# A change to a kernel

A Trainium2 kernel in raw Bass. Each change is traced through the code before it is run; then its result is given, and at the end why.

## The inputs

From the reference program:

~~~python
D_MODEL = 1024
BATCH = 1
SEQ = 1024
DEPTH = 2
DEC_BATCH = 8
DEC_SEQ = 4
PAST_LEN = 256
PAGE_SIZE = 128
N_META = 16
N_A_LAYERS = DEPTH // 2
N_B_LAYERS = DEPTH - N_A_LAYERS
CONV_WIDTH = 3
N_HEADS = 16
HEAD_DIM = D_MODEL // N_HEADS
ATTN_DIM = N_HEADS * HEAD_DIM
D_FF = 4 * D_MODEL
Q_BLOCK = 128
RMS_EPS = 1e-6
FORGET_BIAS = 3.0
NEG_INF = -1e30
kernel_name = "yoco_shortconv_fox_decoder_step"
_drawn_inputs = setup_inputs
def setup_inputs(seed: int = 0) -> dict:
    key = jax.random.key(seed)
    ks = jax.random.split(key, 26)
    f32 = jnp.float32
    n_pages = PAST_LEN // PAGE_SIZE
    n_used = DEC_BATCH * n_pages
    n_pool = (5 * n_used + 3) // 4
    def nrm(k, shape, scale):
        return scale * jax.random.normal(k, shape, f32)
    return {
        "x_prompt": nrm(ks[0], (BATCH, SEQ, D_MODEL), 1.0),
        "x_sample": nrm(ks[1], (DEC_BATCH, DEC_SEQ, D_MODEL), 1.0),
        "cache_k": nrm(ks[2], (n_pool, PAGE_SIZE, N_HEADS, HEAD_DIM), 1.0),
        "cache_v": nrm(ks[3], (n_pool, PAGE_SIZE, N_HEADS, HEAD_DIM), 1.0),
        "cache_logf": jax.nn.log_sigmoid(FORGET_BIAS + nrm(ks[4], (n_pool, PAGE_SIZE, N_HEADS), 1.0)),
        "state_conv": nrm(ks[5], (N_A_LAYERS, DEC_BATCH, CONV_WIDTH - 1, D_MODEL), 1.0),
        "page_table": jax.random.permutation(ks[6], n_pool)[:n_used].reshape(DEC_BATCH, n_pages).astype(jnp.int32),
        "meta_tokens": nrm(ks[7], (N_META, D_MODEL), 1.0),
        "norm_mix": 1.0 + nrm(ks[8], (DEPTH, D_MODEL), 0.02),
        "norm_mlp": 1.0 + nrm(ks[9], (DEPTH, D_MODEL), 0.02),
        "conv_w_in": nrm(ks[10], (N_A_LAYERS, D_MODEL, 3 * D_MODEL), D_MODEL ** -0.5),
        "conv_w": nrm(ks[11], (N_A_LAYERS, CONV_WIDTH, D_MODEL), CONV_WIDTH ** -0.5),
        "conv_w_out": nrm(ks[12], (N_A_LAYERS, D_MODEL, D_MODEL), D_MODEL ** -0.5),
        "norm_kv": 1.0 + nrm(ks[13], (D_MODEL,), 0.02),
        "w_kv": nrm(ks[14], (D_MODEL, 2 * ATTN_DIM), D_MODEL ** -0.5),
        "k_norm": 1.0 + nrm(ks[15], (HEAD_DIM,), 0.02),
        "w_f": nrm(ks[16], (D_MODEL, N_HEADS), 0.5 * D_MODEL ** -0.5),
        "b_f": FORGET_BIAS + nrm(ks[17], (N_HEADS,), 0.1),
        "w_q": nrm(ks[18], (N_B_LAYERS, D_MODEL, ATTN_DIM), D_MODEL ** -0.5),
        "q_norm": 1.0 + nrm(ks[19], (N_B_LAYERS, HEAD_DIM), 0.02),
        "w_o": nrm(ks[20], (N_B_LAYERS, ATTN_DIM, D_MODEL), ATTN_DIM ** -0.5),
        "mlp_w1": nrm(ks[21], (DEPTH, D_MODEL, D_FF), D_MODEL ** -0.5),
        "mlp_w2": nrm(ks[22], (DEPTH, D_FF, D_MODEL), D_FF ** -0.5),
    }
def setup_inputs(seed=0):
    import zlib
    import numpy as np
    out = dict(_drawn_inputs(seed))
    spreads = {}
    factors = {'norm_mlp': 2.736, 'norm_kv': 2.733, 'k_norm': 8.193, 'q_norm': 8.0, 'cache_logf': 16.632}
    for name, (base, spread) in spreads.items():
        noise = np.random.default_rng([zlib.crc32(name.encode()), seed]).standard_normal(out[name].shape)
        drawn = base * np.exp(spread * noise) if base else spread * noise
        out[name] = __import__('jax').numpy.asarray(drawn.astype(out[name].dtype))
    for name, factor in factors.items():
        out[name] = (out[name] * factor).astype(out[name].dtype)
    return out
~~~

## The kernel

This version passes the check below. Parts that the changes do not touch are left out, as marked.

~~~python
from contextlib import ExitStack
import numpy as np
import concourse.bass as bass
from concourse import mybir
F32 = mybir.dt.float32
F32R = mybir.dt.float32r
I32 = mybir.dt.int32
ALU = mybir.AluOpType
ACT = mybir.ActivationFunctionType
P = 128
D = 1024
KC = D // P
# ... lines 13 to 17 left out
TOK = NPR + NS
G = 3
GW = 358
T = G * GW
# ... lines 22 to 33 left out
U_F = [U_OUT + KC]
U_K = U_F[0] + 2
U_V = U_K + KC
U_Q = U_V + KC
U_O = U_Q + KC
U_OS = U_O + KC
U_F.append(U_OS + KC)
N_UNITS = U_F[1] + 2
HALF = TOK // 2
QW = HALF // 2
FFB = 2 * P
NQ = 4 * D // FFB - 1
PRODUCTS = ((0, "A11", "B11"), (1, "S1", "T1"), (2, "A12", "B21"), (3, "S2", "T2"), (0, "S3", "T3"), (2, "A22", "T4"),
            (3, "S4", "B22"))
NPROD = len(PRODUCTS)
# ... lines 49 to 62 stand in the diff
def role_slots(first, moves):
    out = [first]
    for _ in range(NGR - 1):
        out.append({role: out[-1][old] for role, old in moves.items()})
    return out
H_SLOT = role_slots({"A": 0, "B": 1, "C": 2, "D": 4, "G": 5, "F": 3, "E": 9, "X": 7}, H_FROM)
H_HI = (6, 8)
W_SLOT = role_slots({"A": 2, "C": 3, "D": 4, "B": 5, "G": 8, "F": 9, "E": 10, "X": 6}, W_FROM)
W_HI = (0, 1)
SECOND = [[(n, m) for n in range(NP2) for m in range(4)] for _ in range(2)]
SECOND[1][4 * (NP2 - 2):] = [(NP2 - 2, 0), (NP2 - 2, 1), (NP2 - 1, 0), (NP2 - 2, 2), (NP2 - 1, 1), (NP2 - 2, 3), (NP2 - 1, 2),
# ... lines 74 to 81 stand in the diff
    return m if l == 0 or n < NP2 - 2 else m % 3
PAIRS2 = [[pair_at(l, n, m) for n, m in SECOND[l]] for l in range(2)]
Y_TILES = [(0, t) for t in range(9)] + [(1, t) for t in (5, 6, 7, 8, 0, 1, 2, 3, 4)]
Y_WITH = {N2 - 7: (0, 1), N2 - 6: (2, 3), N2 - 5: (4, 5), N2 - 4: (6, 7, 8), N2 - 2: (9, 10)}
Y_TAIL = range(11, 18)
G_MIX = [0, KC]
G_MLP = [2 * KC, 3 * KC]
G_KV = 4 * KC
G_CONV = 5 * KC
G_KN = G_CONV + CW * KC
G_QN = G_KN + 1
N_VEC = G_QN + 1
SPLITS = [G_MIX[0], G_MLP[0], G_KV, G_MIX[1], G_MLP[1]]
SPLIT_AT = [0, 1, 2, 3, 4]
F_SPLIT, F_NORM = [1, 4], [1, 3]
# ... lines 97 to 133 left out
USES = ["M", (1, 0, 144), (2, 0, 272), (3, 0, 400), (4, 16, 528), (5, 0, 512), (5, 512, 656), (6, 0, 512), (6, 512, 784),
        "A", (7, 0, 512), "B", (7, 512, 912), (8, 16, 528), (8, 528, NPR), "C"]
FIRST_KEYS = (4, 8)
NUSE = len(USES)
SHIFTS = {"A": range(0, 4), "B": range(4, 7), "C": range(7, NT)}
REDS = [0 if x in SHIFTS else 2 if x == "M" else 1 for x in USES]
N_RED, N_SH = sum(REDS), len(SHIFTS)
JOIN_AT = {3: "A", 8: "B", 14: "C"}
# ... lines 142 to 144 left out
SHIFT_AT = {4: "A", 5: "B"}
# ... lines 146 to 155 left out
def trunk(nc, a, out):
    ctx = ExitStack()
    with ctx:
# ... lines 159 to 166 left out
        ACC, _ = place("acc", [P, KC, T])
        hid0 = at[0]
        HH, hid1 = place("hid_hi", [P, KC, T], F32R)
        HL, _ = place("hid_lo", [P, KC, T], F32R)
# ... lines 171 to 185 left out
        QS, _ = place("q_all", [P, KC, T], offset=hid1)
        IN, _ = place("tokens_in", [P, NT, D], offset=hid0)
# ... lines 188 to 190 left out
        WL, _ = place("w_lo", [P, 2, KC, P], F32R)
        IDR, _ = place("ident", [P, P], F32R)
# ... lines 193 to 195 left out
        MASK, _ = place("mask", [P, P], F32R, offset=ones0)
# ... lines 197 to 201 left out
        LF, _ = place("gate_logits", [NH, T])
        CST, cst1 = place("conv_states", [P, KC, DB * (CW - 1)], offset=lf0)
        UL, _ = place("conv_last", [P, KC, (DB + 1) * (CW - 1)], offset=cst1)
        VIN, _ = place("vectors_in", [N_VEC, P], offset=lf0 + 1088)
        att0 = at[0]
        XH, _ = place("x_hi", [P, KC, T], F32R)
        XL, _ = place("x_lo", [P, KC, T], F32R)
        R, _ = place("rms_inv", [P, T])
# ... lines 210 to 218 left out
        TRI, _ = place("token_rms_inv", [P, NT], offset=o)
        ot0 = at[0]
        OT, _ = place("out_tiles", [P, NT, P])
# ... lines 222 to 228 left out
        STI, _ = place("states_in", [DB * (CW - 1), D], offset=kw0)
        CO, _ = place("conv_out", [(DB + 1) * (CW - 1), D], offset=kw0)
        YO, _ = place("y_out", [P, NT, D], offset=att0)
        WFR, o = place("wf_raw", [P, KC, NH], offset=kwe)
        WFX, o = place("wf_hi_lo", [P, KC, 3 * NH], F32R, offset=o)
        BF, _ = place("b_f", [NH, 1], offset=att1)
# ... lines 235 to 239 left out
        def block_of(x, k0, n0):
            return x[:, k0:k0 + KC // 2, n0:n0 + HALF]
        XOH, XOL, XOF = {}, {}, {}
        for n, k0, n0 in ((0, 0, 0), (2, KC // 2, 0), (5, 0, HALF), (6, KC // 2, HALF)):
            XOH[n], XOL[n] = block_of(XH, k0, n0), block_of(XL, k0, n0)
        o = hid0
        for n in (1, 3, 4):
            name = PRODUCTS[n][2]
            XOH[n], o = place(f"x_{name}_hi", [P, KC // 2, HALF], F32R, offset=o)
            XOF[n], _ = place(f"x_{name}_f32", [P, KC // 2, HALF], offset=o)
            XOL[n], o = place(f"x_{name}_lo", [P, KC // 2, HALF], F32R, offset=o)
# ... lines 251 to 253 left out
        XOF[5], o = place("x_t4_f32", [P, KC // 2, HALF], offset=tail0)
        assert o <= hid1 + 4 * KC * T
        HP, HPL = both("unit_hidden", [P, UNIT_TILES, TOK], hp0)
        W2P, W2PL = both("unit_w2", [P, UNIT_TILES, D], tail0)
        HPH, o = place("unit_hidden_hi", [P, UNIT_TILES, TOK], F32R, offset=hid0)
        W2PH, o = place("unit_w2_hi", [P, UNIT_TILES, D], F32R, offset=o)
        assert o <= hid0 + 16 * HALF * 2
        hs, ws = 4 * 4 * HALF, 4 * 4 * 512
# ... lines 262 to 264 left out
        HS, HS_R = zip(*[both(f"h_op{i}", [P, 4, HALF], x) for i, x in enumerate(H_AT)])
        U, o = place("u_sum", [P, 4, HALF], offset=t20 + hs)
# ... lines 267 to 270 left out
        WS, WS_R = zip(*[both(f"w_op{i}", [P, 4, 512], x) for i, x in enumerate(W_AT)])
        W_HI0, _ = place("w_op_first_hi", [P, 4, 512], F32R, offset=H_AT[7])
        h_rows = [nc.dram_tensor(f"h_rows{l}", [4 * D, TOK], F32, kind="Internal").ap() for l in range(2)]
# ... lines 274 to 276 left out
        RAWA = {x: quarter(f"raw_{x}", raw0 + wq * n, F32) for n, x in enumerate(("a11", "a12", "a21", "a22"))}
# ... lines 278 to 284 left out
        UB = [T1[:, 0:HALF], T1[:, HALF:TOK], place("u_third", [P, HALF], offset=kw0 + 2 * wq)[0][:, :]]
        U3, U2 = T2[:, 0:HALF], T2[:, HALF:TOK]
        slot = 4 * T + (-4 * T) % 32
        Z, ZN, ZE, ZU = (place(n, [NH, T], offset=hid1 + slot * m)[0]
                         for m, n in enumerate(("gate_z", "gate_neg", "gate_exp", "gate_exp1")))
        LFX, _ = place("gate_logits_lo", [NH, T], offset=hid1 + slot * 2)
        LT, _ = place("logf_tiles", [P, NT, NH], offset=hid1 + slot * 5)
        MASKF, _ = place("mask_f32", [P, P], offset=hid1 + slot * 5 + 1024)
# ... lines 293 to 302 left out
        kh_rows, kl_rows, qh_rows, ql_rows = (nc.dram_tensor(x, [D, NPR], F32, kind="Internal").ap()
# ... lines 304 to 332 left out
        VPG = put("v_page", [P, NPAGE, D])
        KTH = put("k_t_hi", [P, KC, KEYS], F32R)
        KTL = put("k_t_lo", [P, KC, KEYS], F32R)
        VPH = put("v_page_hi", [P, NPAGE, D], F32R)
        VN, _ = place("v_new", [3 * NS, D], offset=decode_end[0])
        VPL = put("v_page_lo", [P, NPAGE, D], F32R)
        VD = put("v_new_hi_hi_lo", [3 * NS, D], F32R)
        SX = put("d_cross", [HQ, KEYS])
        MBX = put("mask_and_cross", [HQ, KEYS])
        OD = put("d_out", [HQ, D])
# ... lines 343 to 360 left out
        MW, _ = place("mask_wide", [HQ, NH, DQ], offset=heads0 + 128)
        put, early = areas(att1 - 4 * (2 * NPAGE * D + DB * NPAGE * NH))
        assert early[0] >= max(late_end[0], prompt_end[0]), (early[0], late_end[0], prompt_end[0])
        KPG = put("k_page", [P, 2, NPAGE, D])
# ... lines 365 to 387 left out
        m_done, m1_kept, m_read = sem("m_done"), sem("m1_kept"), sem("m_read")
        u_fin, hf_done = sem("u_fin"), sem("hf_done")
        h_out = [sem(f"h_out{i}") for i in range(3)]
        second_hi, second_lo = sem("second_hi"), sem("second_lo")
        down_done, down_read = sem("down_done"), sem("down_read")
        w_in, h_in = dict(zip("ABCD", in_loaded[1:5])), dict(zip("BCD", in_loaded[5:8]), A=in_loaded[8])
        h_sum, w_sum = sem("h_sum"), sem("w_sum")
# ... lines 395 to 467 left out
        def unit(c, i=0, stride=2, hi=XH, lo=XL, ready=None, mid=None, groups=range(G), bank=lambda s, g: G * s + g,
# ... lines 469 to 472 left out
            for k in range(KC):
# ... lines 474 to 477 left out
                for n, (w, x) in enumerate(((WH, hi), (WH, lo), (WL, hi))):
# ... lines 479 to 486 left out
        def residual_hi(split, m):
            act.activation(XH[:, m], ACC[:, m], ACT.Copy,
                           scale=vecs[:, bass.ds(SPLITS[split] + m, 1)]).then_inc(x_hi, 1)
        def residual_lo(split, m):
            dve.wait_ge(x_hi, 8 * SPLIT_AT[split] + m + 1)
            dve.scalar_tensor_tensor(XL[:, m], ACC[:, m], vecs[:, bass.ds(SPLITS[split] + m, 1)],
# ... lines 493 to 520 left out
        def rms_column_root(s):
# ... lines 522 to 524 left out
            act.activation(TRI2[:, 0:NT - 1], sums[:, 0:NT - 1], ACT.Sqrt, scale=1.0 / D, bias=epst[:, 0:1])\
               .then_inc(t_root, 1)
            act.activation(TRI2[0:LAST, NT - 1:NT], sums[0:LAST, NT - 1:NT], ACT.Sqrt, scale=1.0 / D,
# ... lines 528 to 577 left out
        def pair(p):
            return PS[:, 2 * p:2 * p + 2, 0:QW]
        def two(x):
            return x.rearrange("p (g w) -> p g w", g=2)
        def half(x, h):
            return x[:, HALF * h:HALF * h + HALF]
        def flat(x):
            return x[:, :, :].rearrange("p k c -> p (k c)")
        def load_a(w, Q, b, i):
            for j, to in enumerate((("a11", "a12"), ("a21", "a22"))[i]):
                sp.dma_start(RAWA[to][:, :, :], w.rearrange("(k p) n -> p k n", p=P)[:, 4 * j:4 * j + 4,
                             bass.ds(FFB * b + P * i, P)]).then_inc(a_loaded[i], 16)
        def a_round(B, n):
            if n == 0 or n == 2:
                act.wait_ge(a_loaded[0], 32 * B + 32)
            elif n == 1 or n == 3:
# ... lines 594 to 603 left out
        def a_sums(B, x):
            a11, a12, a21, a22 = (flat(RAWA[q]) for q in ("a11", "a12", "a21", "a22"))
            if x == 1:
                dve.wait_ge(a_loaded[1], 32 * B + 32)
                dve.tensor_tensor(flat(S1F), a21, a22, ALU.add).then_inc(a_sum, 1)
            elif x == 2:
# ... lines 610 to 612 left out
            elif x == 3:
                dve.wait_ge(a_sum, 4 * B + 2)
                dve.tensor_tensor(flat(S2F), a21, a22, ALU.add).then_inc(a_sum, 1)
# ... lines 616 to 618 left out
        def product(Q, n, l=0, first=False):
# ... lines 620 to 622 left out
            elif n > 4:
                pe.wait_ge(m_read, NREAD * Q + n - 4)
            elif not first:
                pe.wait_ge(m_read, NREAD * Q + (-4, -2, -1, 0)[n])
            elif n == 3:
# ... lines 628 to 633 left out
            for k in range(KC // 2):
                for j, (w, x) in enumerate(((SH[n], XOH[n]), (SH[n], XOL[n]), (SL[n], XOH[n]))):
# ... lines 636 to 641 left out
        def plain_downs(l):
            pe.wait_ge(second_lo, NLO * l + 2)
            for i, (m, h) in enumerate(PLAIN):
                p = i % 4
                if i < 4:
                    pe.wait_ge(m_read, NREAD * (NQ * l + NQ - 1) + PLAIN_READ[i])
                else:
                    pe.wait_ge(down_read, NDOWN * l + i - 3)
                for k in range(UNIT_TILES):
                    for j, (w, x) in enumerate(((W2PH, HPH), (W2PH, HPL), (W2PL, HPH))):
                        for g in range(2):
                            a = HALF * h + QW * g
                            mm = pe.matmul(PS[:, 2 * p + g, 0:QW], w[:, k, P * m:P * m + P], x[:, k, a:a + QW],
                                           start=(k == 0 and j == 0), stop=(k == UNIT_TILES - 1 and j == 2))
                mm.then_inc(down_done, 1)
        def second_at(l, n, m):
            return NDOWN * l + len(PLAIN) + SECOND[l].index((n, m)) + 1
        def steps_done(l, n):
            return NDOWN * l + len(PLAIN) + 4 * (n + 1)
        def h_op(n):
            g, s = divmod(n, STEPS)
            return HS_R[H_HI[n % 2]], HS_R[H_SLOT[g][H_ROLE[s]]]
        def w_op(n):
            g, s = divmod(n, STEPS)
            return W_HI0 if n == 0 else WS_R[W_HI[n % 2]], WS_R[W_SLOT[g][W_ROLE[s]]]
        def second_product(l, i):
            n, m = SECOND[l][i]
# ... lines 669 to 674 stand in the diff
            else:
                pe.wait_ge(down_read, NDOWN * l + 12 + p + 1)
            (hh, hl), (wh, wl) = h_op(n), w_op(n)
            for k in range(tiles):
                for j, (w, x) in enumerate(((wh, hh), (wh, hl), (wl, hh))):
                    for g in range(2):
                        mm = pe.matmul(PS[:, 2 * p + g, 0:QW], w[:, k, P * m:P * m + P], x[:, k, QW * g:QW * g + QW],
                                       start=(k == 0 and j == 0), stop=(k == tiles - 1 and j == 2))
            mm.then_inc(down_done, 1)
        def h_flat(tile, n):
            return tile[:, 0:GROUP[n // STEPS] // 2, :].rearrange("p k c -> p (k c)")
        def op_hi(l, n, to, raw):
            if n > 1:
                act.wait_ge(down_done, steps_done(l, n - 2))
            act.activation(h_flat(to, n), h_flat(raw, n), ACT.Copy).then_inc(second_hi, 1)
        def weight_op_hi(l, n):
            g, role = n // STEPS, W_ROLE[n % STEPS]
            if n == 0:
                act.wait_ge(m_done, NPROD * NQ * (l + 1))
            elif n < 3:
                act.wait_ge(down_done, NDOWN * l + len(PLAIN))
            if role in "ABD":
                act.wait_ge(w_in[role], weights_in(l, g, role))
            else:
                act.wait_ge(w_sum, weight_sums(l, g, MADE_BY[role]))
            op_hi(l, n, w_op(n)[0], WS[W_SLOT[g][role]])
        def hidden_op_hi(l, n):
            g, role = n // STEPS, H_ROLE[n % STEPS]
            if n == 1:
                act.wait_ge(h_out[0], 32 * NQ * (l + 1))
                act.wait_ge(h_out[1], 16 * NQ * (l + 1))
            if role in "ABD":
                act.wait_ge(h_in[role], hidden_in(l, g, role))
            else:
                act.wait_ge(h_sum, hidden_sums(l, g, MADE_BY[role]))
            op_hi(l, n, h_op(n)[0], HS[H_SLOT[g][role]])
        def op_lo(n, pieces, raw):
# ... lines 712 to 723 stand in the diff
            return H_IN[role] + 16 * (NGR * l + g + 1)
        def weights_in(l, g, role):
            return W_IN[role] + 16 * (NGR * l + g + 1 + ((l + 1) if role == "A" else 0))
        def hidden_sums(l, g, x):
            return 4 * (NGR * l + g) + x
        def weight_sums(l, g, x):
            return NSUM * l + KC // 2 + 4 * g + x
        def hidden_sum(l, g, x):
            t = {role: h_flat(HS[H_SLOT[g][role]], STEPS * g) for role in "ABCDEFG"}
            if x > 1:
                dve.wait_ge(h_sum, hidden_sums(l, g, x - 1))
            if x == 1:
                dve.wait_ge(h_in["C"], hidden_in(l, g, "C"))
                dve.wait_ge(h_in["A"], hidden_in(l, g, "A"))
                to, p, q = "E", "C", "A"
            elif x == 2:
                dve.wait_ge(h_in["D"], hidden_in(l, g, "D"))
                to, p, q = "C", "C", "D"
            elif x == 3:
                if g:
                    dve.wait_ge(down_done, steps_done(l, STEPS * (g - 1) + 4))
                to, p, q = "F", "A", "C"
            else:
                dve.wait_ge(h_in["B"], hidden_in(l, g, "B"))
                if g:
                    dve.wait_ge(down_done, steps_done(l, STEPS * (g - 1) + 5))
                to, p, q = "G", "B", "F"
            dve.tensor_tensor(t[to], t[p], t[q], ALU.subtract).then_inc(h_sum, 1)
        def weight_sum(l, g, x):
            t = {role: h_flat(WS[W_SLOT[g][role]], STEPS * g) for role in "ABCDEFG"}
            if x > 1:
                dve.wait_ge(w_sum, weight_sums(l, g, x - 1))
            if x == 1:
                dve.wait_ge(w_in["C"], weights_in(l, g, "C"))
                dve.wait_ge(w_in["D"], weights_in(l, g, "D"))
                to, p, q, op = "E", "C", "D", ALU.add
            elif x == 2:
                dve.wait_ge(w_in["A"], weights_in(l, g, "A"))
                to, p, q, op = "C", "C", "A", ALU.subtract
            elif x == 3:
                if g:
                    dve.wait_ge(down_done, steps_done(l, STEPS * (g - 1) + 4))
                to, p, q, op = "F", "C", "D", ALU.add
            else:
                dve.wait_ge(w_in["B"], weights_in(l, g, "B"))
                if g:
                    dve.wait_ge(down_done, steps_done(l, STEPS * (g - 1) + 5))
                to, p, q, op = "G", "B", "F", ALU.subtract
            dve.tensor_tensor(t[to], t[p], t[q], op).then_inc(w_sum, 1)
# ... lines 773 to 791 stand in the diff
            x = two(half(ACC[:, m], h))
            dve.tensor_tensor(x, pair(i % 4), x, ALU.add).then_inc(down_read, 1)
        def mlp_pool(l):
            pool.wait_ge(unit_done, U_F[l])
# ... lines 796 to 805 stand in the diff
        QUARTERS = ((0, 0), (1, 1), (1, 0), (0, 1))
        USLOT = (0, 1, 0, 2)
        def hidden_square(B, q):
            act.wait_ge(u_fin, 4 * B + q + 1)
            act.activation(UB[USLOT[q]], UB[USLOT[q]], ACT.Square).then_inc(hf_done, 1)
        def relu_scaled(B, q):
            h = QUARTERS[q][1]
            dve.wait_ge(m_read, NREAD * B + (1, 4, 6, 7)[q])
            dve.scalar_tensor_tensor(UB[USLOT[q]], UB[USLOT[q]], 0.0, half(R, h), ALU.max, ALU.mult).then_inc(u_fin, 1)
        READS = (("c11", 3, 2), ("u2", 4, 3), ("u3", 5, 0), ("c22", 5, 1), ("u4", 5, 1), ("c21", 6, 2), ("c12", 7, 3))
        NREAD = len(READS)
        def u_sum(B, x):
            name, product_no, p = READS[x - 1]
            dve.wait_ge(m_done, NPROD * B + product_no)
            if x < 3:
                dve.wait_ge(m1_kept, B + 1)
                if x == 2:
                    dve.wait_ge(m_read, NREAD * B + 1)
                other = U2
            else:
                dve.wait_ge(m_read, NREAD * B + x - (1 if x < 6 else 2))
                other = U2 if x in (3, 5, 7) else U3
            if name == "c11":
                ge(dve, h_out[0], 32 * B)
            elif name == "c21":
                ge(dve, h_out[0], 32 * B + 16)
            elif name == "c22":
                ge(dve, h_out[1], 16 * B)
            elif name == "c12":
                ge(dve, h_out[2], 16 * B)
            to = {"c11": UB[0], "u2": U2, "u3": U3, "c22": UB[1], "u4": U2, "c21": UB[0], "c12": UB[2]}[name]
            dve.tensor_tensor(two(to), pair(p), two(other), ALU.add).then_inc(m_read, 1)
# ... lines 838 to 855 left out
        def max_logits(h, u):
# ... lines 857 to 871 left out
            elif x == "M":
                for j, i in enumerate(FIRST_KEYS):
# ... lines 874 to 884 left out
        def reduce_max(h, u):
            _, hh = head(h)
            x, bank, axis = USES[u], bank_of(h, u), mybir.AxisListType.X
# ... lines 888 to 896 left out
            else:
                i, a, b = x
                to = NMX[:, i - 1, 1 + a // 512:2 + a // 512]
                if b == max_rows(i)[0] + P:
# ... lines 901 to 903 left out
                    dve.tensor_tensor_reduce(out=MASKED_ROW[n][:, 0:b - a], in0=PS[:, bank, 0:b - a],
                                             in1=WIDE_MASK[n][:, 512 - (b - a):512], scale=1.0, scalar=-3e38,
                                             op0=ALU.add, op1=ALU.max, accum_out=to).then_inc(red_done, 1)
# ... lines 907 to 923 left out
        def logits(t):
# ... lines 925 to 934 left out
            for c, j, q0, w, keys, bank, col in GROUPS[g]:
# ... lines 936 to 944 left out
                elif diagonal and not paired:
# ... lines 946 to 992 left out
        def weigh_values(t, uses=()):
# ... lines 994 to 1000 left out
            for c, j, q0, n, keys, bank, col in GROUPS[g]:
# ... lines 1002 to 1013 left out
                for use in uses[k:] if done else uses[k:k + 1]:
                    if isinstance(use, int):
                        late_norm(use)
                    elif use:
# ... lines 1018 to 1099 left out
        def d_max(b):
# ... lines 1101 to 1105 left out
            dve.tensor_tensor(MBX[:, :], MBC[:, :], SX[:, :], ALU.add).then_inc(dx_done, 1)
            dve.wait_ge(dx_done, 2 * b + 2)
            dve.tensor_tensor_reduce(out=SD[:, 0:KEYS], in0=PS[0:HQ, D_ROWS, 0:KEYS], in1=MBX[:, :], scale=-SCALE,
                                     scalar=3e38, op0=ALU.add, op1=ALU.min, accum_out=DST[:, 0, c:c + 1])\
# ... lines 1110 to 1181 left out
        def d_output(b):
            act.wait_ge(do_done, b + 1)
            w = HQ + 2 * DQ
            for hh in range(2):
                for m0, m1 in ((0, KC - 1), (KC - 1, KC)):
                    half = slice(HD * hh, HD * hh + HD)
                    src = PS[half, D_TURN, w * m0 + DQ * hh:w * (m1 - 1) + DQ * hh + DQ] if m1 - m0 == 1 else \
                        PS[half, D_TURN, DQ * hh:DQ * hh + w * (KC - 1)].rearrange("p (m x) -> p m x", x=w)[:, :, 0:DQ]
                    to = QS[half, m0, NPR + DQ * b:NPR + DQ * b + DQ] if m1 - m0 == 1 else \
                        QS[half, m0:m1, NPR + DQ * b:NPR + DQ * b + DQ]
# ... lines 1192 to 1209 left out
        def staged_free(eng, n):
            if n == 2 * KC - 1:
                eng.wait_ge(st_kept[0], 32 * KC)
            elif n < 2 * KC - 2:
# ... lines 1214 to 1380 left out
        def attention_scalar(square, root, inverse, stage_hi):
# ... lines 1382 to 1384 left out
            keep_shift(0, "C")
            exp_logits(1)
            for t in range(2, NG * HEADS):
# ... lines 1388 to 1394 left out
                if 0 < h < HEADS - 1 and g == 0:
                    keep_shift(h, "C")
                elif h == HEADS - 2 and g == NG - 1:
                    keep_shift(h + 1, "C")
# ... lines 1399 to 1582 left out
        def mask_rows():
            dve.wait_ge(d_const, 11)
            dve.tensor_reduce(M4[:, :], MW[:, :, :].rearrange("r h j -> r j h"), mybir.AxisListType.X, ALU.add)\
# ... lines 1586 to 1589 left out
        def past_scan(seqs):
            dve.wait_ge(past_kept, 6)
            for b in seqs:
                dve.tensor_tensor_scan(CS[:, b], heads1[0:NH, 0:1].bitcast(F32).to_broadcast([NH, KEYS]), CS[:, b],
                                       0.0, ALU.mult, ALU.add).then_inc(d_sums, 1)
        def add_prompt(n):
            dve.wait_ge(unit_done, U_O + n + 1)
            s = n % 2
            dve.tensor_tensor(banks(ACC[:, n])[:, 0:2], PS[:, 2 * s:2 * s + 2, 0:GW], banks(ACC[:, n])[:, 0:2], ALU.add)\
# ... lines 1599 to 1660 left out
                pe.wait_ge(lp_loaded, 16 * DB * NPAGE)
                pe.wait_ge(red_done, N_RED * HEADS)
                pe.wait_ge(nm_kept, N_SH * HEADS)
            ge(pe, past_kept, g - 1)
            for x in range(4):
                mm = pe.transpose(PS[0:NH, 4 + g % 2, P * x:P * x + P], LPG[:, 4 * g + x], ident[:, :])
            mm.then_inc(past_done, 1)
        def o_ready(k):
            pe.wait_ge(o_lo, k + 1)
        def sample_ready(k):
            if k == 0:
                pe.wait_ge(rest_lo, KC + 1)
        def turn_y(j):
            c, t = Y_TILES[j]
            tok, rows = sides(t)
# ... lines 1676 to 1683 stand in the diff
            mm.then_inc(aux_done, 1)
        def turn_y_with(i):
            for j in Y_WITH.get(i, ()):
                turn_y(j)
        def y_scalar():
            for j, (c, t) in enumerate(Y_TILES):
                rows, n = sides(t)[1], AX_Y + j
                act.wait_ge(aux_done, n + 1)
                act.activation(YO[0:rows, t, 512 * c:512 * c + 512], PS[0:rows, 6 + n % 2, :], ACT.Copy)\
                   .then_inc(aux_read, 1)
        def store_y():
            y, ys = out["y_prompt"][0], out["y_sample"].rearrange("b t d -> (b t) d")
            for j, (c, t) in enumerate(Y_TILES):
                f = slice(512 * c, 512 * c + 512)
# ... lines 1698 to 1700 left out
                elif t < NT - 1:
# ... lines 1702 to 1713 left out
        def _(sync):
# ... lines 1715 to 1722 left out
            def mixer(i):
                for m2 in range(2):
                    for j in range(3):
                        load_unit(a["conv_w_in"][0], 0, MIX_COL[j] * D + P * m2 + 2 * P * i,
# ... lines 1727 to 1738 left out
            def store_hidden(l, b, q):
                k, h = QUARTERS[q]
                sp.wait_ge(hf_done, 4 * b + (4 * (NQ * l - 1) + q + 1))
                rows = h_rows[l].rearrange("(b k p) n -> b k p n", k=2, p=P)[bass.ds(b, 1), k]
                sp.dma_start(rows.rearrange("b p n -> (b p) n")[:, HALF * h:HALF * h + HALF], UB[USLOT[q]])\
                  .then_inc(h_out[USLOT[q]], 16)
            def load_hidden_op(l, g, role):
                tiles = GROUP[g] // 2
                t0, h = GROUP_AT[g] + tiles * (role in "BD"), int(role in "CD")
                last = NQ * l + (GROUP_AT[g] + GROUP[g] - UNIT_TILES) // 2
                if role == "A":
                    sp.wait_ge(h_out[0], 32 * last)
                    sp.wait_ge(h_out[1], 16 * last)
                    sp.wait_ge(h_out[2], 16 * last)
                sp.dma_start(HS[H_SLOT[g][role]][:, 0:tiles, :],
                             h_rows[l].rearrange("(k p) n -> p k n", p=P)[:, t0:t0 + tiles, HALF * h:HALF * h + HALF])\
                  .then_inc(h_in[role], 16)
            def load_weight_op(l, g, role):
                tiles = GROUP[g] // 2
# ... lines 1758 to 1761 left out
            def mlp(l):
# ... lines 1763 to 1765 left out
                for i in range(2):
                    sp.wait_ge(w_lo, U_F[l] + i + 1)
                    load_a(w1, NQ * l, 1, i)
                sp.wait_ge(xo_lo, 16 * l + 16)
                sp.dma_start(W2P[:, :, :], w2.rearrange("(k p) n -> p k n", p=P)[:, 0:UNIT_TILES, :]).then_inc(w_in["A"], 16)
                with sp.Fori(1, NQ) as b:
                    sp.wait_ge(m_done, NPROD * b + (NPROD * NQ * l - 4))
                    load_a(w1, NQ * l + b, b + 1, 0)
                    sp.wait_ge(a_lo, NPROD * b + (NPROD * NQ * l - 1))
                    load_a(w1, NQ * l + b, b + 1, 1)
                    for q in range(4):
                        store_hidden(l, b, q)
                store_hidden(l, NQ, 0)
                sp.wait_ge(m_done, NPROD * (NQ * l + NQ - 1) + 4)
                load_weight_op(l, 0, "A")
                load_weight_op(l, 0, "C")
                sp.wait_ge(m_done, NPROD * (NQ * l + NQ - 1) + 5)
                load_weight_op(l, 0, "D")
                load_weight_op(l, 0, "B")
                store_hidden(l, NQ, 1)
                store_hidden(l, NQ, 2)
                sp.wait_ge(m_done, NPROD * NQ * (l + 1))
                for role in "ACD":
                    load_hidden_op(l, 0, role)
                store_hidden(l, NQ, 3)
                load_hidden_op(l, 0, "B")
                for g in range(1, NGR):
                    for s, role in enumerate(LOAD_ORDER):
                        sp.wait_ge(down_done, steps_done(l, STEPS * (g - 1) + s))
# ... lines 1795 to 1808 left out
            sp.wait_ge(down_done, steps_done(0, STEPS * (NGR - 1) - 1))
            for n in range(2 * KC):
                load_unit(a["w_kv"], 0, P * n, U_K + n)
                if n == 1:
                    sp.wait_ge(down_read, NDOWN)
# ... lines 1814 to 1833 left out
        def _(gpsimd):
# ... lines 1835 to 1838 left out
            pool.memset(ACC[:, :, TOK:T], 0.0).then_inc(const_ready, 1)
# ... lines 1840 to 1843 left out
        def _(scalar):
# ... lines 1845 to 1855 left out
            for t in range(NT):
# ... lines 1857 to 1863 left out
                for c in range(2):
                    n = ax_in(t, c)
                    act.wait_ge(aux_done, n + 1)
                    act.activation(ACC[:, 4 * c:4 * c + 4, tok:tok + rows],
# ... lines 1868 to 1877 left out
            act.activation(TRI[:, :], TSQ[:, :], ACT.Sqrt, scale=1.0 / D, bias=epst[:, 0:1]).then_inc(t_root, 1)
# ... lines 1879 to 1898 left out
            def norm_squares(l, m):
                s = F_NORM[l]
                if m == 0:
                    act.activation(T2[:, 0:T], ACC[:, m], ACT.Square).then_inc(x_ssq, 1)
                else:
                    act.wait_ge(x_ssq, KC * (s - 1) + m)
                    act.activation(T1[:, :], ACC[:, m], ACT.Square).then_inc(x_sq, 1)
            def f_hidden(l, k):
                act.wait_ge(unit_read, U_F[l] + k + 1)
                act.activation(HP[:, k], T1[:, 0:TOK], ACT.Square).then_inc(second_hi, 1)
            def plain_hidden_hi(l):
                act.wait_ge(m_done, NPROD * (NQ * l + NQ - 1) + 2)
                act.wait_ge(second_hi, NHI * l + 2)
                act.activation(HPH[:, :, :], HP[:, :, :], ACT.Copy).then_inc(second_hi, 1)
            def plain_weight_hi(l):
                act.wait_ge(w_in["A"], W_IN["A"] + 16 * (NGR * l + l + 1))
                act.activation(W2PH[:, :, :], W2P[:, :, :], ACT.Copy).then_inc(second_hi, 1)
# ... lines 1916 to 1936 left out
            def mlp(l):
                s, Q0 = F_NORM[l], NQ * l
                rms_split_hi(s)
                act.wait_ge(unit_done, U_F[l])
                for k in range(4):
                    act.activation(XOF[4][:, k], half(ACC[:, 4 + k], 1), ACT.Copy, scale=gain(l, 4 + k)).then_inc(xo_f32, 1)
                for k in range(4):
                    act.wait_ge(w_sum, NSUM * l + k + 1)
# ... lines 1945 to 1954 left out
                a_round(Q0, 1)
                rms_rows(AX_ST[s] + 1)
                f_hidden(l, 0)
                act.wait_ge(unit_done, U_F[l] + 2)
                a_round(Q0, 2)
                a_round(Q0, 3)
                for k in range(4):
                    act.wait_ge(xo_sum, 12 * l + 8 + k + 1)
                    act.activation(XOH[5][:, k], XOF[5][:, k], ACT.Copy).then_inc(xo_hi, 1)
                f_hidden(l, 1)
                keep_m1(Q0)
                with act.Fori(Q0, Q0 + NQ - 1) as Q:
                    block(Q)
                block(Q0 + NQ - 1, l)
# ... lines 1969 to 1974 stand in the diff
                residual_hi(1, m)
                norm_squares(0, m)
            mlp(0)
            round_unit(U_K)
# ... lines 1979 to 1985 stand in the diff
            act.activation(T2[:, 0:T], ACC[:, 0], ACT.Square).then_inc(x_ssq, 1)
            def gate_logits(g):
                act.wait_ge(aux_done, AX_F + g + 1)
                b, c = 6 + (AX_F + g) % 2, slice(g * GW, (g + 1) * GW)
                act.activation(LF[:, c], PS[0:NH, b, 0:GW], ACT.Copy).then_inc(gate_hi, 1)
                act.activation(LFX[:, c], PS[2 * NH:3 * NH, b, 0:GW], ACT.Copy).then_inc(aux_read, 1)
            for m in range(1, KC):
                ge(act, x_ssq, 8 + m - 1)
                act.activation(KW[:, m % 2], ACC[:, m], ACT.Square).then_inc(x_sq, 1)
                if m >= KC - 2:
                    gate_logits(m - KC + 2)
            rms_split_hi(2)
            gate_logits(2)
            def head_square(u0, n, part):
# ... lines 2000 to 2095 left out
            for n in range(KC - 1):
# ... lines 2097 to 2100 left out
                if n == 5:
                    keep_shift(0, "A")
# ... lines 2103 to 2113 left out
        def _(vector):
# ... lines 2115 to 2123 left out
            def token_squares(t):
# ... lines 2125 to 2127 left out
                dve.tensor_tensor_reduce(out=T1[0:rows, 0:D], in0=IN[0:rows, t], in1=IN[0:rows, t], scale=1.0,
                                         scalar=0.0, op0=ALU.mult, op1=ALU.add, accum_out=TSQ[0:rows, t:t + 1])\
# ... lines 2130 to 2134 left out
            for m in range(1, KC):
# ... lines 2136 to 2138 left out
                elif m == 5:
# ... lines 2140 to 2151 left out
            def mixer(i, first=False):
                for m2 in range(2):
# ... lines 2154 to 2172 left out
                    for j in range(CW):
# ... lines 2174 to 2177 left out
                        for to, x in src:
                            if j == 0:
                                dve.tensor_scalar(to, x, tap, None, ALU.mult).then_inc(conv_step, 1)
                            else:
                                dve.scalar_tensor_tensor(to, x, tap, to, ALU.mult, ALU.add)\
# ... lines 2183 to 2192 left out
            def add_residual(c, i, m):
                u = c + 2 * i
                dve.wait_ge(unit_done, u + 1)
                dve.tensor_tensor(banks(ACC[:, m]), result(c), banks(ACC[:, m]), ALU.add).then_inc(unit_read, 1)
            def add_squares(f, m):
                dve.wait_ge(x_sq, (KC - 1) * f + m)
                dve.wait_ge(x_ssq, KC * f + m)
                dve.tensor_tensor(T2[:, 0:T], T2[:, 0:T], KW[:, m % 2], ALU.add).then_inc(x_ssq, 1)
            def gain(l, m):
                return vecs[:, SPLITS[F_SPLIT[l]] + m:SPLITS[F_SPLIT[l]] + m + 1]
            def norm_sum(l, m):
# ... lines 2204 to 2206 left out
                dve.tensor_tensor(T2[:, 0:T], T2[:, 0:T], T1[:, :], ALU.add).then_inc(x_ssq, 1)
# ... lines 2208 to 2211 left out
            def x_third(l, k):
                dve.wait_ge(xo_f32, 4 * l + k + 1)
                dve.scalar_tensor_tensor(XOF[4][:, k], half(ACC[:, k], 1), gain(l, k), XOF[4][:, k], ALU.mult, ALU.subtract)\
                   .then_inc(xo_sum, 1)
            def x_second(l, k):
                dve.wait_ge(xo_sum, 12 * l + k + 1)
                dve.scalar_tensor_tensor(XOF[3][:, k], half(ACC[:, k], 0), gain(l, k), XOF[4][:, k], ALU.mult, ALU.subtract)\
                   .then_inc(xo_sum, 1)
            def x_fourth(l, k):
                dve.wait_ge(xo_sum, 12 * l + 4 + k + 1)
                dve.scalar_tensor_tensor(XOF[5][:, k], half(ACC[:, 4 + k], 0), gain(l, 4 + k), XOF[3][:, k], ALU.mult,
                                         ALU.subtract).then_inc(xo_sum, 1)
            def x_sum_lo(l, i, n, k):
# ... lines 2225 to 2227 left out
                elif n == 3:
                    dve.wait_ge(xo_sum, 12 * l + 8 + k + 1)
                dve.tensor_tensor(XOL[n][:, k], XOF[n][:, k], XOH[n][:, k].bitcast(F32), ALU.subtract).then_inc(xo_lo, 1)
            def f_relu(l, k):
# ... lines 2232 to 2235 left out
                else:
                    dve.wait_ge(second_hi, NHI * l + 1)
                dve.scalar_tensor_tensor(banks(T1[:, :]), result(U_F[l] + k), 0.0, banks(R[:, :]), ALU.max, ALU.mult)\
                   .then_inc(unit_read, 1)
            def plain_hidden_lo(l):
                dve.wait_ge(second_hi, NHI * l + 3)
                dve.tensor_tensor(HPL[:, :, :], HP[:, :, :], HPH[:, :, :].bitcast(F32), ALU.subtract).then_inc(second_lo, 1)
            def plain_weight_lo(l):
                dve.wait_ge(second_hi, NHI * l + 4)
# ... lines 2245 to 2274 left out
            def mlp(l, with_last=None):
                s, Q0 = F_NORM[l], NQ * l
# ... lines 2277 to 2298 left out
                f_relu(l, 0)
                a_cut(Q0, 1)
                for k in range(4):
                    x_sum_lo(l, 2, 4, k)
                f_relu(l, 1)
                a_sums(Q0, 3)
                a_sums(Q0, 4)
                a_cut(Q0, 2)
                a_cut(Q0, 3)
                for k in range(4):
                    x_sum_lo(l, 3, 5, k)
                dve.wait_ge(second_hi, NHI * l + 2)
                block(Q0, first=True)
                with dve.Fori(Q0 + 1, Q0 + NQ - 1) as Q:
                    block(Q)
# ... lines 2314 to 2341 stand in the diff
                cut_unit(U_OUT + m + 2)
                add_residual(U_OUT + m, 0, m)
                if m > 1:
                    norm_sum(0, m - 1)
                residual_lo(1, m)
            norm_sum(0, KC - 1)
            def keys_split(n, m):
                if n == NP2 - 2 and m in (1, 2):
                    cut_unit(U_K + m - 1)
                if n == NP2 - 2 and m == 3:
                    residual_lo(2, 0)
                if n == NP2 - 1:
                    residual_lo(2, m + 1 if m < 3 else 4)
            mlp(0, keys_split)
            dve.memset(R[:, TOK:T], 1.0).then_inc(t_ssq, 1)
# ... lines 2357 to 2410 left out
            dve.tensor_tensor(LF[:, :], LF[:, :], LFX[:, :], ALU.add).then_inc(gate_lo, 1)
# ... lines 2412 to 2414 left out
            dve.tensor_scalar(Z[:, :], Z[:, :], BF[:, 0:1], None, ALU.add).then_inc(gate_step, 1)
# ... lines 2416 to 2418 left out
            dve.tensor_scalar(ZU[:, :], ZE[:, :], 1.0, None, ALU.add).then_inc(gate_step, 1)
# ... lines 2420 to 2433 left out
            dve.tensor_tensor_scan(C8[:, :], heads1[0:NH, 0:1].bitcast(F32).to_broadcast([NH, NPR]), LF[:, 0:NPR],
                                   0.0, ALU.mult, ALU.add).then_inc(gate_step, 1)
# ... lines 2436 to 2481 left out
            for m in range(KC):
                dve.wait_ge(unit_done, U_OS + m + 1)
                dve.tensor_tensor(ACC[:, m, 2 * GW:T], PS[:, G * (m % 2), 0:GW], ACC[:, m, 2 * GW:T], ALU.add)\
# ... lines 2485 to 2492 left out
        def _(tensor):
# ... lines 2494 to 2545 left out
            def mlp(l, then=None):
                s, Q0 = F_NORM[l], NQ * l
# ... lines 2548 to 2555 left out
                with pe.Fori(Q0 + 1, Q0 + NQ) as Q:
# ... lines 2557 to 2584 left out
            pe.wait_ge(down_read, NDOWN - 2)
            unit(U_K, ready=x_ready(2))
            pe.wait_ge(down_read, NDOWN)
# ... lines 2588 to 2653 left out
_OUTS = (("y_prompt", (1, SEQ, D)), ("y_sample", (DB, DQ, D)), ("k_prompt", (1, NPR, NH, HD)),
         ("v_prompt", (1, NPR, NH, HD)), ("logf_prompt", (1, NPR, NH)), ("conv_prompt", (1, 1, CW - 1, D)),
         ("k_sample", (DB, DQ, NH, HD)), ("v_sample", (DB, DQ, NH, HD)), ("logf_sample", (DB, DQ, NH)),
         ("conv_sample", (1, DB, CW - 1, D)))
# ... lines 2658 to 2671 left out
~~~

## The check

Each version is built for the chip and then run in the instruction-level simulator with its race detector on. The run must end, and the outputs must be finite and agree with the reference within bounds. A version can fail by a data race, a semaphore race, a deadlock, NaN or inf, wrong values, a read of memory that it has not written, or a refusal by the build. The simulator fills memory that was never written with NaN and refuses most reads of bytes that still belong to an earlier tile. The race detector takes semaphore waits and drains, with what follows from them, as order. Queue order serves between TensorE's matmuls and transposes, except in the row-tile case below; on another engine it does not order a compute instruction's write after an earlier compute instruction's read, whatever the distance. It also counts as data races, when nothing orders them, two engines on one PSUM bank and 32-partition quadrant, reads included; two matmuls from different row tiles of one tiling mode into one bank and quadrant; and two Pool instructions in which different Q7 cores both read or both write the same 16 partitions, the cores being counted from each operand's start partition. A wait on an engine's compute instruction covers its earlier compute instructions. Most reads of SBUF or PSUM bytes last written under another tensor's name are refused, padding included.

## Change 1, to the kernel above

~~~diff
--- before.py
+++ after.py
@@ -49,14 +49,14 @@
 PLAIN = [(m, h) for h in range(2) for m in range(KC)]
 PLAIN_READ = (3, 5, 6, 7)
 UNIT_TILES = 2
-GROUP = [6, 8, 8, 8]
+GROUP = [8, 8, 8, 6]
 GROUP_AT = [UNIT_TILES + sum(GROUP[:g]) for g in range(len(GROUP))]
 NGR = len(GROUP)
 STEPS = 7
 NP2 = STEPS * NGR
-H_ROLE, W_ROLE = "ABFEDCG", "ABFEGCD"
-H_FROM = {"A": "A", "B": "E", "C": "B", "D": "F", "E": "X", "F": "D", "G": "C", "X": "G"}
-W_FROM = {"A": "A", "B": "E", "C": "B", "D": "F", "E": "X", "F": "G", "G": "C", "X": "D"}
+H_ROLE, W_ROLE = "EAFBDCG", "EAFBGCD"
+H_FROM = {"A": "E", "B": "B", "C": "A", "D": "F", "E": "X", "F": "D", "G": "C", "X": "G"}
+W_FROM = {"A": "E", "B": "B", "C": "A", "D": "F", "E": "X", "F": "G", "G": "C", "X": "D"}
 SUMS_BEFORE = {"A": 3, "B": 4, "C": 3, "D": 3, "E": 1, "F": 4, "G": 4}
 MADE_BY = {"E": 1, "C": 2, "F": 3, "G": 4}
 LOAD_ORDER = "ACDB"
@@ -74,8 +74,8 @@
                              (NP2 - 1, 3)]
 N2 = len(SECOND[0])
 NDOWN = len(PLAIN) + N2
-NHI, NLO = 4 + 2 * NP2, 2 + 2 * NP2
-NSUM = KC // 2 + 4 * NGR + 3
+NHI, NLO = 4 + 2 * NP2 + 4, 2 + 2 * NP2
+NSUM = KC // 2 + 4 * NGR
 W_IN = {"A": 16, "B": 16, "C": 16, "D": 16}
 H_IN = {"A": 32, "B": 16, "C": 16, "D": 16}
 def pair_at(l, n, m):
@@ -669,6 +669,8 @@
             p, s, tiles = PAIRS2[l][i], n % STEPS, GROUP[n // STEPS] // 2
             if m == 0:
                 pe.wait_ge(second_lo, NLO * l + 2 + 2 * n + 2)
+            if n == 2:
+                pe.wait_ge(second_hi, NHI * l + 4 + 6 + m + 1)
             before = [x for x in range(i) if PAIRS2[l][x] == p]
             if before:
                 pe.wait_ge(down_read, NDOWN * l + len(PLAIN) + before[-1] + 1)
@@ -712,12 +714,12 @@
             dve.tensor_tensor(h_flat(pieces[1], n), h_flat(raw, n), h_flat(pieces[0], n).bitcast(F32), ALU.subtract)               .then_inc(second_lo, 1)
         def hidden_op_lo(l, n):
             g, role = n // STEPS, H_ROLE[n % STEPS]
-            dve.wait_ge(second_hi, NHI * l + 4 + 2 * n + 2)
+            dve.wait_ge(second_hi, NHI * l + 4 + 2 * n + 2 + (4 if n > 2 else 0))
             dve.wait_ge(h_sum, hidden_sums(l, g, SUMS_BEFORE[role]))
             op_lo(n, h_op(n), HS[H_SLOT[g][role]])
         def weight_op_lo(l, n):
             g, role = n // STEPS, W_ROLE[n % STEPS]
-            dve.wait_ge(second_hi, NHI * l + 4 + 2 * n + 1)
+            dve.wait_ge(second_hi, NHI * l + 4 + 2 * n + 1 + (4 if n > 2 else 0))
             dve.wait_ge(w_sum, weight_sums(l, g, SUMS_BEFORE[role]))
             op_lo(n, w_op(n), WS[W_SLOT[g][role]])
         def hidden_in(l, g, role):
@@ -773,19 +775,24 @@
         def second_add(l, i):
             n, m = SECOND[l][i]
             dve.wait_ge(down_done, NDOWN * l + len(PLAIN) + i + 1)
-            if n == 0 and m == 0:
-                dve.wait_ge(h_out[2], 16 * NQ * (l + 1))
-            if n == NP2 - 2 and m == 0:
-                dve.wait_ge(w_sum, weight_sums(l, NGR, 2))
             u, c11, c12 = U[:, m], half(ACC[:, m], 0), half(ACC[:, m], 1)
             c21, c22 = half(ACC[:, KC // 2 + m], 0), half(ACC[:, KC // 2 + m], 1)
-            targets = ((u, c11), (c11,), (u,), (c12, c22), (c12,), (c21, c22), (c21,))[n % STEPS]
-            for j, to in enumerate(targets):
-                if n == 0 and j == 0:
-                    mm = dve.tensor_copy(two(to), pair(PAIRS2[l][i]))
-                else:
-                    mm = dve.tensor_tensor(two(to), pair(PAIRS2[l][i]), two(to), ALU.add)
+            targets = ((c12, c22), (u, c11), (u,), (c11,), (c12,), (c21, c22), (c21,))[n % STEPS]
+            if n == 1:
+                targets = (c11,)
+            elif n == 2:
+                dve.wait_ge(second_hi, NHI * l + 4 + 6 + m + 1)
+            for to in targets:
+                mm = dve.tensor_tensor(two(to), pair(PAIRS2[l][i]), two(to), ALU.add)
             mm.then_inc(down_read, 1)
+        def first_u(l, m):
+            if m == 0:
+                act.wait_ge(h_out[2], 16 * NQ * (l + 1))
+            act.wait_ge(down_done, second_at(l, 1, m))
+            act.activation(two(U[:, m]), pair(m), ACT.Copy).then_inc(second_hi, 1)
+        def add_u(m0, h):
+            to = ACC[:, m0:m0 + KC // 2, HALF * h:HALF * h + HALF]
+            dve.tensor_tensor(to, to, U[:, :, :], ALU.add)
         def plain_add(l, i):
             m, h = PLAIN[i]
             dve.wait_ge(down_done, NDOWN * l + i + 1)
@@ -796,10 +803,6 @@
             pool.wait_ge(unit_read, U_F[l])
             for k in range(KC // 2):
                 pool.tensor_tensor(XOF[1][:, k], half(ACC[:, k], 1), half(ACC[:, k], 0), ALU.subtract).then_inc(w_sum, 1)
-            for x, (m0, h) in enumerate(((KC // 2, 0), (KC // 2, 1), (0, 1))):
-                pool.wait_ge(down_read, second_at(l, NP2 - 5 + x, 3))
-                to = ACC[:, m0:m0 + KC // 2, HALF * h:HALF * h + HALF]
-                pool.tensor_tensor(to, to, U[:, :, :], ALU.add).then_inc(w_sum, 1)
         def keep_m1(B):
             act.wait_ge(m_done, NPROD * B + 1)
             act.activation(two(U2), pair(0), ACT.Copy).then_inc(m1_kept, 1)
@@ -1676,8 +1679,6 @@
             n = AX_Y + j
             pe.wait_ge(aux_read, n - 1)
             pe.wait_ge(down_read, second_at(1, NP2 - (3 if c == 0 else 2 if t > 4 else 1), 3))
-            if c == 0:
-                pe.wait_ge(w_sum, weight_sums(1, NGR, 3))
             for k in range(4):
                 mm = pe.transpose(PS[0:rows, 6 + n % 2, P * k:P * k + P], ACC[:, 4 * c + k, tok:tok + rows],
                                   ident[:, :])
@@ -1969,6 +1970,9 @@
                 for n in range(NP2):
                     weight_op_hi(l, n)
                     hidden_op_hi(l, n)
+                    if n == 2:
+                        for m in range(KC // 2):
+                            first_u(l, m)
             for m in range(KC):
                 round_unit(U_OUT + m + 2)
                 act.wait_ge(unit_read, U_OUT + m + 1)
@@ -1979,7 +1983,6 @@
             round_unit(U_K + 1)
             for m in range(KC):
                 act.wait_ge(down_read, second_at(0, NP2 - (3 if m < 4 else 1), m % 4))
-                act.wait_ge(w_sum, weight_sums(0, NGR, 3))
                 residual_hi(2, m)
             act.wait_ge(gate_w_loaded, 16)
             act.activation(WFX[:, :, 0:NH], WFR[:, :, :], ACT.Copy).then_inc(gate_hi, 1)
@@ -2314,28 +2317,36 @@
                 block(Q0 + NQ - 1, l)
                 for i in range(len(PLAIN)):
                     plain_add(l, i)
-                    if i in (6, 8, 10):
-                        if i == 6:
-                            dve.wait_ge(m_read, NREAD * NQ * (l + 1))
-                            dve.wait_ge(h_out[2], 16 * NQ * (l + 1))
-                        hidden_sum(l, 0, i // 2 - 2)
-                    if i == 11:
+                    if i in (1, 3, 11):
+                        weight_sum(l, 0, {1: 1, 3: 2, 11: 3}[i])
+                    elif i == 6:
+                        dve.wait_ge(m_read, NREAD * NQ * (l + 1))
+                        dve.wait_ge(h_out[2], 16 * NQ * (l + 1))
+                        hidden_sum(l, 0, 1)
+                    elif i == 8:
                         weight_op_lo(l, 0)
-                    if i == 12:
+                    elif i == 9:
                         hidden_op_lo(l, 0)
-                    if i == 14:
-                        hidden_sum(l, 0, 4)
-                    if i in (1, 3, 5, 7):
-                        weight_sum(l, 0, i // 2 + 1)
                 for i in range(N2):
                     n, m = SECOND[l][i]
-                    if m == 0 and n < NP2 - 1:
+                    if 0 < n < NP2 - 1 and m == 0:
                         hidden_op_lo(l, n + 1)
                     second_add(l, i)
-                    if m == 0 and n < NP2 - 1:
+                    if 0 < n < NP2 - 1 and m == 0:
                         weight_op_lo(l, n + 1)
-                    if n < NP2 - STEPS and n % STEPS > 2 and m in (1, 2):
+                    if n == 0:
+                        (lambda: hidden_sum(l, 0, 2), lambda: hidden_sum(l, 0, 3), lambda: hidden_op_lo(l, 1),
+                         lambda: weight_op_lo(l, 1))[m]()
+                    elif n == 1 and m in (1, 2):
+                        (hidden_sum if m == 1 else weight_sum)(l, 0, 4)
+                    elif n < NP2 - STEPS and n % STEPS > 2 and m in (1, 2):
                         (hidden_sum if m == 1 else weight_sum)(l, n // STEPS + 1, n % STEPS - 2)
+                    elif n == NP2 - 5 and m == 3:
+                        add_u(0, 1)
+                    elif n == NP2 - 4 and m == 1:
+                        add_u(KC // 2, 0)
+                    elif n == NP2 - 3 and m == 1:
+                        add_u(KC // 2, 1)
                     if with_last:
                         with_last(n, m)
             for m in range(KC):
~~~

### Trace

1. The diff, hunk by hunk.
   - Constants: `GROUP` becomes [8, 8, 8, 6]. `H_ROLE` and `W_ROLE` become "EAFBDCG" and "EAFBGCD". The slot moves `H_FROM` and `W_FROM` follow the new order.
   - Counts: `NHI` grows by 4 (60 to 64 with NP2 = 28). `NSUM` loses its 3.
   - `second_product`: step 2 gains a wait on `second_hi` (ACT copies into U).
   - `hidden_op_lo`, `weight_op_lo`: the `second_hi` targets gain 4 for n > 2.
   - `second_add`: new target table, with special cases at n = 1 and n = 2. The waits on `h_out[2]` and on `w_sum` are dropped.
   - New `first_u` (ACT, PSUM pair m to U[:, m], `second_hi`) and new `add_u` (DVE, U into ACC, no semaphore).
   - `mlp_pool`: the three Pool additions of U are removed.
   - `turn_y` and the `residual_hi(2, m)` loop: their `w_sum` waits are removed.
   - ACT `mlp`: four `first_u` calls after n = 2.
   - DVE `mlp`: the sums and the low parts are rescheduled, and `add_u` is called at n = 23, 24 and 25.

2. Counts. GROUP still sums to 30, so `GROUP_AT` = [2, 10, 18, 26] and UNIT_TILES + 30 = 32 hidden tiles are covered. `second_hi` per layer is 4 + 56 + 4 = 64, as `NHI` says. `w_sum` per layer is 4 (Pool, XOF[1]) + 16 = 20, and `NSUM` = 4 + 16 agrees, since the three Pool increments went together with the 3.

3. Does the ACT order match the `second_hi` offsets? ACT issues weight and hidden for n = 0, 1, 2 (values 5 to 10), then four `first_u` (11 to 14), then n = 3 (15, 16). `hidden_op_lo` at n = 3 waits for 4 + 6 + 2 + 4 = 16. Step 2's products wait for 4 + 6 + m + 1 = 11 to 14. These agree.

4. U's first value. Old step 0 copied into U. Now the product at n = 1 leaves pair(m), DVE adds it to c11 and ACT copies it to U[:, m]. Both only read that bank, but on two engines, so do the reads overlap? `second_add` for n = 1 waits `down_done` for its product, and `first_u` waits `second_at(l, 1, m)`, the same value. Nothing printed orders the DVE read of `pair(m)` against the ACT read of `pair(m)`. The check counts two engines on one bank and quadrant, reads included. The Trainium skill's PSUM page says that ScalarE-read with VectorE-read also collides. This is a candidate race at l = 0, n = 1, if execution reaches both reads.

5. DVE schedule at the head, l = 0, g = 0. In the plain loop: i = 1 `weight_sum` 1, i = 3 `weight_sum` 2, i = 6 `hidden_sum` 1 (`h_sum` = 1), i = 8 `weight_op_lo(0)`, i = 9 `hidden_op_lo(0)`, i = 11 `weight_sum` 3. Role E needs one sum on each side, which is present before i = 8 and i = 9. ACT's operands for n = 0 wait on `w_sum` 1 and `h_sum` 1, both already made, so i = 8 and i = 9 proceed.

6. Step n = 0 in the second loop. After `second_add` the lambda tuple runs: m = 0 `hidden_sum` 2 (`h_sum` = 2), m = 1 `hidden_sum` 3 (`h_sum` = 3), m = 2 `hidden_op_lo(l, 1)`, m = 3 `weight_op_lo(l, 1)`. n = 1 has role A with `SUMS_BEFORE["A"]` = 3. Hidden has 3, and weight has 3 from i = 11. ACT's n = 1 copies need no sum for role A. This goes through.

7. Step n = 1, m = 0. The loop body begins with `if 0 < n < NP2 - 1 and m == 0: hidden_op_lo(l, n + 1)`, that is `hidden_op_lo(l, 2)`. Its role is `H_ROLE[2]` = "F". The wait is `dve.wait_ge(h_sum, hidden_sums(l, g, SUMS_BEFORE[role]))` with the unchanged `"F": 4`, so the target is 4 * 0 + 4 = 4. What is `h_sum` then? It is 3, from step 6.

8. Where does the fourth increment come from? `hidden_sum(l, 0, 4)` is issued by `elif n == 1 and m in (1, 2)` at m = 1, which stands after the m = 0 iteration on the same vector queue. Before the change it ran at plain i = 14; the diff removes that line. `h_sum` is incremented in the printed code only by `hidden_sum`, and the formula `4 * (NGR * l + g) + x` leaves no room for another source. The vector queue is in order, so the wait for 4 holds back the instruction that would make it 4.

9. Could the wait be met earlier some other way? The target is needed in substance too: sum 4 computes G = B - F from raw F, and the low part of F overwrites F's slot. The weight side has the same shape: `weight_op_lo(l, 2)` at n = 1, m = 0 waits for `weight_sums(0, 0, 4)`, while `weight_sum(l, 0, 4)` is issued at m = 2. Both stops are independent of timing.

10. Does the bank question of step 4 come first? `first_u(0)` needs `down_done` for product (1, 0) and ACT's n = 2 copies. Those need `h_sum` 3, `w_sum` 4 (`MADE_BY["F"]` is 3, so weight sum 3 within the layer) and step 0 done, all available. So ACT may read pair(0). DVE's `second_add` for (1, 0), however, stands behind the blocked `hidden_op_lo(l, 2)` and never issues. The two reads therefore do not meet before the stop.

11. Later places, briefly. `add_u(0, 1)` follows `second_add` at n = 23, m = 3 (23 % 7 = 2, target u). It reads U[:, 3] with no wait on `down_read`, so nothing printed orders that vector read after the write just before it. The vector page of the Trainium skill says such a same-engine read-after-write is not made safe by the pipeline drain. This is a second fault, but it lies far behind n = 1.

12. Weighing. The certain and earliest fault is the wait for `h_sum` >= 4 at l = 0, n = 1, m = 0, queued ahead of its only source on the same engine. PE then stalls at step 2, lacking `second_lo`, and the other engines follow. The PSUM read pair and the unguarded `add_u` read are races that execution should not reach. The forecast is a hang.

Verdict before the run: it deadlocks (chance of passing: 2 in 100).

### Result

The version deadlocked.

~~~text
DeadlockException: Deadlock detected!
simulate(): machine quiescent with 12 timeline(s) still parked — deadlock:
  Core 0: DVE waits for an instruction of its own.
  The program has branches, so an instruction said to be still to come may never run.
  Core 0: DVE is stuck at I-5666 (TensorTensor, kernel.py:714): h_sum (Sem155) is 3 and must be >= 4. DVE I-5676 (TensorTensor, kernel.py:753) would add 1, but comes 6 instructions after this wait, on the same engine; 28 more instructions would add to it.
  Core 0: ACT is stuck at I-2388 (EventSemaphore, just before kernel.py:691): w_sum (Sem156) is 7 and must be >= 8. PL I-1961 (TensorTensor, kernel.py:805) would add 1, but comes 50 instructions after I-1876, where PL is stuck; 32 more instructions would add to it.
  Core 0: PL is stuck at I-1876 (Memset, kernel.py:1328): x_ssq (Sem127) is 8 and must be >= 16. DVE I-6193 (TensorTensor, kern
~~~

## Trying a fix

Steps 7 and 8 found it: I-5666 waits for h_sum 4; I-5676 follows it on DVE. Both fourth sums must precede step 2's low parts. Steps 4 and 11 name two further faults; `add_u(KC // 2, 1)` also lacks order before step 26's c22 additions.

~~~diff
--- before.py
+++ after.py
@@ -789,5 +789,5 @@
             if m == 0:
                 act.wait_ge(h_out[2], 16 * NQ * (l + 1))
-            act.wait_ge(down_done, second_at(l, 1, m))
+            act.wait_ge(down_read, second_at(l, 1, m))
             act.activation(two(U[:, m]), pair(m), ACT.Copy).then_inc(second_hi, 1)
         def add_u(m0, h):
@@ -2338,13 +2338,15 @@
                         (lambda: hidden_sum(l, 0, 2), lambda: hidden_sum(l, 0, 3), lambda: hidden_op_lo(l, 1),
                          lambda: weight_op_lo(l, 1))[m]()
-                    elif n == 1 and m in (1, 2):
-                        (hidden_sum if m == 1 else weight_sum)(l, 0, 4)
+                        if m == 3:
+                            hidden_sum(l, 0, 4)
+                            weight_sum(l, 0, 4)
                     elif n < NP2 - STEPS and n % STEPS > 2 and m in (1, 2):
                         (hidden_sum if m == 1 else weight_sum)(l, n // STEPS + 1, n % STEPS - 2)
                     elif n == NP2 - 5 and m == 3:
+                        dve.wait_ge(down_read, second_at(l, n, m))
                         add_u(0, 1)
                     elif n == NP2 - 4 and m == 1:
                         add_u(KC // 2, 0)
-                    elif n == NP2 - 3 and m == 1:
+                    elif n == NP2 - 4 and m == 3:
                         add_u(KC // 2, 1)
                     if with_last:
~~~

Both fourth sums now precede `hidden_op_lo(l, 2)`. ACT copies a pair into U after DVE's addition has read it. The wait at step 23 orders U, and the last `add_u`, moved to step 24, lies ahead of the additions whose `down_read` counts step 26's products need. No count changes. The main risk is the left-out placement: hidden slot 1 instead of slot 0 now serves the last group, while loads for the next units start after step 20. Chance of passing: 66 in 100.

The patched version passed the check.

The pass confirms that the deadlock is gone; the patched version was not run on a chip. It cures the fault: both fourth sums stay after step 0 and only move ahead of their waits. The placement risk in the forecast, which rests on left-out lines, brought no failure. The hunks for the bank reads, the wait at step 23 and the move to step 24 are not proven singly. Step 25 loses its place for the last `add_u`.

## Why change 1 failed

A count that only an in-order engine's own instructions can bring to the target can be waited for on that engine only behind those instructions. The rule comes from the code and the message; the Trainium skill calls the vector queue strict FIFO, so a chip would hang as well (not run).

In the first kernel hidden sum 4 ran at plain `i == 14` and weight sum 4 at i = 7, before the second loop.

The trace in hindsight. Steps 6 to 8 decided it. Step 10 is false in "Those need `h_sum` 3, `w_sum` 4": the weight target is `weight_sums(0, 0, 3)` = 4 + 3 = 7. Step 5 has the same slip: its `w_sum` 1 for ACT at n = 0 is `weight_sums(0, 0, 1)` = 4 + 1 = 5. The stop is unaffected.

The first run ended before the faults of steps 4 and 11 could show. The patched version orders both: `first_u` waits for `down_read` of the addition at n = 1, and a wait at step 23 stands before the first `add_u`. The trace did not name the missing order after the last `add_u`: at m = 0 and 1 of step 26, the products waited only for additions issued before it.

To carry over. When sums and their consumers are rescheduled on one in-order engine, list for each wait the instruction that brings the count to its target. If it is on the same queue, check that it is issued earlier there; if it is on another engine, check that it does not itself depend on something behind the wait.
